# A change to a kernel

A Trainium2 kernel in raw Bass. Each change is traced through the code before it is run; then its result is given, and at the end why.

## The inputs

From the reference program:

~~~python
D_MODEL = 1024
BATCH = 1
SEQ = 1024
DEPTH = 2
DEC_BATCH = 8
DEC_SEQ = 4
PAST_LEN = 8192
PAGE_SIZE = 128
MIX_WIDTH = D_MODEL
MLA_DIM = MIX_WIDTH // 2
RWKV_DIM = MIX_WIDTH // 4
CONV_DIM = MIX_WIDTH - MLA_DIM - RWKV_DIM
MLA_HEADS = 8
MLA_V_DIM = MLA_DIM // MLA_HEADS
MLA_NOPE_DIM = 64
MLA_ROPE_DIM = 32
MLA_Q_RANK = 192
MLA_KV_RANK = 128
ROPE_THETA = 10000.0
ATTN_SCALE = (MLA_NOPE_DIM + MLA_ROPE_DIM) ** -0.5
Q_BLOCK = 128
RWKV_HEAD_DIM = 64
RWKV_HEADS = RWKV_DIM // RWKV_HEAD_DIM
DECAY_LORA = 64
ICLR_LORA = 64
GATE_LORA = 128
GN_EPS = 64e-5
CONV_WIDTH = 3
MLA_PROJ = MLA_Q_RANK + MLA_KV_RANK + MLA_ROPE_DIM
RWKV_PROJ = 3 * RWKV_DIM + DECAY_LORA + ICLR_LORA + GATE_LORA
CONV_PROJ = 3 * CONV_DIM
IN_COLS = MLA_PROJ + RWKV_PROJ + CONV_PROJ
N_GROUPS = 4
EXPERTS_PER_GROUP = 8
N_EXPERTS = N_GROUPS * EXPERTS_PER_GROUP
TOP_K = 2
EXPERT_FF = 256
MOE_BLOCK = 128
ALPHA = (2 * DEPTH) ** 0.25
BETA = (8 * DEPTH) ** -0.25
LN_EPS = 1e-5
RMS_EPS = 1e-6
~~~

The reference program's inputs, by name, type and shape:

~~~text
x_prompt: float32 [1, 1024, 1024]
x_sample: float32 [8, 4, 1024]
cache_ckv: float32 [2, 640, 128, 128]
cache_krope: float32 [2, 640, 128, 32]
state_wkv: float32 [2, 8, 4, 64, 64]
state_shift: float32 [2, 8, 1024]
state_conv: float32 [2, 8, 2, 256]
page_table: int32 [8, 64]
ln_in_g: float32 [1024]
ln_in_b: float32 [1024]
w_in: float32 [2, 1024, 2144]
g_qn: float32 [2, 192]
w_uq: float32 [2, 192, 8, 96]
g_kvn: float32 [2, 128]
w_uk: float32 [2, 128, 8, 64]
w_uv: float32 [2, 128, 8, 64]
mu_shift: float32 [2, 1024]
w0: float32 [2, 256]
w_decay: float32 [2, 64, 256]
a0: float32 [2, 256]
w_iclr: float32 [2, 64, 256]
w_gate_out: float32 [2, 128, 256]
k_k: float32 [2, 256]
k_a: float32 [2, 256]
r_k: float32 [2, 4, 64]
lnx_g: float32 [2, 256]
lnx_b: float32 [2, 256]
conv_w: float32 [2, 3, 256]
w_out: float32 [2, 1024, 1024]
ln1_g: float32 [2, 1024]
ln1_b: float32 [2, 1024]
w_group_router: float32 [2, 1024, 4]
b_group_router: float32 [2, 4]
w_expert_router: float32 [2, 1024, 32]
b_expert_router: float32 [2, 32]
w_exp_gate: float32 [2, 32, 1024, 256]
w_exp_up: float32 [2, 32, 1024, 256]
w_exp_down: float32 [2, 32, 256, 1024]
ln2_g: float32 [2, 1024]
ln2_b: float32 [2, 1024]
~~~

## The kernel

This version passes the check below. Parts that the changes do not touch are left out, as marked.

~~~python
from contextlib import ExitStack
import math
import numpy as np
import concourse.bass as bass
from concourse import mybir
F32 = mybir.dt.float32
I32 = mybir.dt.int32
ACT = mybir.ActivationFunctionType
ALU = mybir.AluOpType
AX = mybir.AxisListType
ds = bass.ds
L, D, P = 2, 1024, 128
SEQ, NB, NT = 1024, 8, 4
NPT = SEQ // P
# ... lines 15 to 131 left out
        self.sem, self.count, self.made = sem, {}, 0
# ... lines 133 to 136 left out
    def at(self, stage, step):
        return self.count[stage, step]
# ... lines 139 to 160 left out
DVE_S0 = ("2ssx 1sq1 1rr1 2sg 2kk 1sq2 1rr2 1off1 1off2 1off3 1wt 2rows 1vm 1u0 1um 2kkx 2logs 1y 1st0 1hnx 1conv 1z 1yn 2qn 2qr 2kk2 2rkv 2kn 2gramD 2gram23 2sq0 "
# ... lines 162 to 165 left out
DVE_SEAM = ("1off2 2sg 2ssx 2kk 1off3 1z 2rows 1wt 1u0 1st0 1conv 1u1 1st1 1y 2kkx 2logs 2qr 2kk2 2rkv").split()
# ... lines 167 to 171 left out
def plan(T):
    heads, three = range(NH), range(3)
    T["dve"].plan("init", ["zero", "idx"])
    for l in range(L + 1):
# ... lines 176 to 227 left out
        for i in range(NPT + 1):
            if i:
                two = i > 4
                pts = [[f"pt{h}.0"] + ([f"pt{h}.1"] if two else []) for h in heads]
                if i == NPT:
                    T["pe_b"].plan(("att", l, i - 1), ["s0"])
                    T["pe_b"].plan(("satt", l, i - 1), PE_SATT[-1:])
                T["pe_b"].plan(("att", l, i - 1), ["s0", "s1"][i == NPT:] + sum([pts[h] + ([f"s{h + 2}"] if h + 2 < NH else []) + ([f"pv{h // 2}"] if h % 2 else [])
# ... lines 236 to 240 left out
                T["act_b"].plan(("att", l, i - 1), begun + sum([([f"p{h + 1}"] if h + 1 < NH else []) + pts[h] for h in range(3, NH)], []) + ["R"])
                T["dve_b"].plan(("att", l, i - 1), [f"s{h}" for h in heads] + ["rden", "a"])
            if i < NPT:
                T["pe_b"].plan(("satt", l, i), PE_SATT if i + 1 < NPT else PE_SATT[:-1])
                T["act_b"].plan(("satt", l, i), ACT_SATT)
                T["dve_b"].plan(("satt", l, i), DVE_SATT)
# ... lines 247 to 273 left out
def build(nc, a, o, scratch):
    with ExitStack() as ctx:
        def sem(name):
            return ctx.enter_context(nc.semaphore(name))
        T = {n: Track(sem(n + "_done")) for n in "pe act dve pool pe_a act_a dve_a pool_a pe_b act_b dve_b pe_s act_s dve_s".split()}
        plan(T)
        pe_m, act_m, dve_m, pool_m, pe_a, act_a, dve_a, pool_a, pe_b, act_b, dve_b, pe_s, act_s, dve_s = T.values()
# ... lines 281 to 284 left out
        lnr_in, state_in, w_mix_in, window_in = (sem(n) for n in ("lnr_in", "state_in", "w_mix_in", "window_in"))
        w_in_s = [sem(f"w_in_s{j}") for j in range(5)]
        pd_out, pm_out = [sem(f"pd_out{u}") for u in four], [sem(f"pm_out{u}") for u in range(2)]
        xs_in, cv_in, row_in, rows_out, st_out = (sem(n) for n in ("xs_in", "cv_in", "row_in", "rows_out", "st_out"))
# ... lines 289 to 300 left out
        carry, xss, cvss, shp, cvs = sb("carry", [P, 16]), sb("xss", [P, 8, WS]), sb("cvss", [P, 6, WS]), sb("shp", [P, 8, WS]), sb("cvs", [P, 96])
# ... lines 302 to 405 left out
        def _(sp):
            def load_layer(l):
                if l:
# ... lines 409 to 412 left out
                    sp.wait_ge(dve_b.sem, dve_b.at(("att", l - 1, NPT - 1), "a"))
# ... lines 414 to 469 left out
            def load_conv(l, i):
                if i:
                    sp.wait_ge(dve_a.sem, dve_a.at(("a", l, i - 1), "conv"))
# ... lines 473 to 481 left out
            def begin_output(l):
# ... lines 483 to 486 left out
                for k in (0, 2, 4, 5):
                    load_w_out(l, k)
                sp.wait_ge(dve_a.sem, dve_a.at(("a", l, NPT - 1), "conv"))
                sp.dma_start(o["cv_p"][l], cvp[:, :, P:P + LEAD]).then_inc(cvp_out, 16)
                sp.wait_ge(pe_a.sem, pe_a.at(("a", l, NPT - 1), "st1"))
                sp.wait_ge(dve_a.sem, dve_a.at(("a", l, NPT - 1), "y"))
                for k in (3, 6, 7):
                    load_w_out(l, k)
                sp.wait_ge(cvp_out, 16 * (l + 1))
                load_w_out(l, 1)
                sp.dma_start(o["wkv_p"][l], ST[:].rearrange("p f v -> p (f v)")).then_inc(st_out, 16)
                sp.dma_start(o["sh_p"][l], carry[:, 8:16]).then_inc(st_out, 16)
            def load_w_out(l, k):
                sp.dma_start(w_out[:, k, :], a["w_out"][l][:, D * k:D * k + D]).then_inc(w_out_s[OUT_PLACE[k]], 16)
            def store_mixC(l, i):
                W = WS if i == NPT else P
                sp.wait_ge(act_a.sem, act_a.at(("a", l, i), "mixT"))
                sp.wait_ge(dve_a.sem, dve_a.at(("a", l, i), "conv"))
                sp.dma_start(mixed(i)[:, 4:8, :W], mixC[:, :, :W]).then_inc(mixC_out, 16)
            def store_mixA(l, i):
                sp.wait_ge(dve_b.sem, dve_b.at(("att", l, i), "a"))
                sp.dma_start(mixed(i)[:, 0:4, :], mixA[:]).then_inc(mixA_out, 16)
            def load_gu(l, e):
                sp.dma_start(wB[e % B_SLOTS][:, 0:4096], a["w_gu"][l * NE + e]).then_inc(guB_in[e % B_SLOTS], 16)
            def load_dn(l, e):
                sp.dma_start(wB[e % B_SLOTS][:, 4096:SLOT], a["w_dn"][l * NE + e]).then_inc(dnB_in[e % B_SLOTS], 16)
            def first_experts(l):
                sp.wait_ge(pe_b.sem, pe_b.at(("att", l, NPT - 1), "R"))
                sp.wait_ge(act_b.sem, act_b.at(("att", l, NPT - 1), "R"))
                sp.wait_ge(dve_b.sem, dve_b.at(("att", l, NPT - 1), "a"))
                sp.wait_ge(mixA_out, 16 * NPT * (l + 1))
                for e in three:
                    load_gu(l, e)
                    load_dn(l, e)
                sp.wait_ge(pe_m.sem, pe_m.at(("out", l, TILES - 1), "q1"))
                load_gu(l, 3)
                load_dn(l, 3)
                sp.wait_ge(pe_m.sem, pe_m.at(("lg", l, TILES - 1), "lg"))
                sp.wait_ge(x_out, 16 * TILES * (l + 1))
                load_gu(l, 4)
                load_dn(l, 4)
            def later_experts(l):
                for e in range(B_SLOTS, NE):
                    sp.wait_ge(pe_m.sem, pe_m.at(("moe", l), f"gu{e - B_SLOTS}"))
                    load_gu(l, e)
                    sp.wait_ge(pe_m.sem, pe_m.at(("moe", l), f"dn{e - B_SLOTS}"))
                    load_dn(l, e)
                    if e == 16 and l + 1 < L:
                        load_state(l + 1)
            sp.dma_start(cst[:], a["cst"]).then_inc(consts_in, 16)
            sp.dma_start(flat(pidx), a["pidx"]).then_inc(consts_in, 16)
            for l in range(L):
                if l == 0:
                    load_norm(0)
                    load_state(0)
                    load_w_in(0)
                    load_layer(0)
                for t in four:
                    store_rows_in(l, t)
                for f in range(NF):
                    store_feature(l, 0, f)
                if l == 0:
                    sp.wait_ge(dve_m.sem, dve_m.at("init", "zero"))
                    for q in range(2):
                        sp.dma_start(mixd[NPT][:, 512 * q:512 * q + 512], stage[4][:]).then_inc(zero_out, 16)
                    sp.dma_start(pd.rearrange("(f p) t -> p f t", p=P)[:, :, 0:LEAD], stage[4][:, 0:NF * LEAD].rearrange("p (f t) -> p f t", f=NF)).then_inc(zero_out, 16)
                for f in range(NF):
                    store_feature(l, 1, f)
                for t in range(4, TILES):
                    store_rows_in(l, t)
                if l == 0:
                    sp.wait_ge(zero_out, 48)
                load_tile(l, NPT)
                sp.dma_start(wukT, a["wukT"][l]).then_inc(window_in, 16)
                sp.dma_start(window[:], a["window"]).then_inc(window_in, 16)
                sp.dma_start(stS, a["stS"][l].rearrange("p (b f v) -> p b f v", b=NB, f=2)).then_inc(window_in, 16)
                for i in [NPT] + list(range(NPT)):
                    store_cache(l, i)
                    if i == NPT:
                        load_tile(l, 0)
# ... lines 567 to 579 stand in the diff
                        sp.dma_start(o["wkv_s"][l].rearrange("p (b f v) -> p b f v", b=NB, f=2), stS).then_inc(st_out, 16)
                        sp.dma_start(o["cv_s"][l], cvs[:]).then_inc(st_out, 16)
                sp.wait_ge(mixC_out, 16 * TILES * (l + 1))
                sp.wait_ge(pe_b.sem, pe_b.at(("satt", l, NB - 1), "v3"))
                sp.dma_start(lnr1[:], a["ln1"][l:l + 1].to_broadcast([P, 2 * D])).then_inc(ln1_in, 16)
                sp.dma_start(flat(wr), a["wr"][l]).then_inc(ln1_in, 16)
                for n, i in enumerate(OUT_ORDER):
                    u = n % 3
                    if n >= 3:
                        sp.wait_ge(pe_m.sem, pe_m.at(("out", l, n - 3), "q1"))
                    if n == 3:
                        sp.wait_ge(act_s.sem, act_s.at(("sfin", l), "a"))
                        sp.dma_start(mixed(NPT)[:, 0:4, :WS], mixAs[:]).then_inc(mixS_out, 16)
                    if i == NPT - 1:
                        store_mixA(l, NPT - 1)
                        sp.wait_ge(mixA_out, 16 * NPT * (l + 1))
                    if i == NPT:
                        sp.wait_ge(mixS_out, 16 * (l + 1))
                    if n == 1:
                        sp.wait_ge(st_out, 80 * (l + 1))
                    if n:
                        sp.dma_start(o_mixT[u][:], mixd[i]).then_inc(mixT_in[u], 16)
                    if n >= 3:
                        sp.wait_ge(dve_m.sem, dve_m.at(("out", l, n - 3), "x"))
                    sp.dma_start(o_h[u][:], y_dram[i * P:i * P + P]).then_inc(hx_in[u], 16)
                sp.dma_start(rcst[:], a["rcst"]).then_inc(rcst_in, 16)
                first_experts(l)
                later_experts(l)
                load_norm(l + 1)
                if l + 1 < L:
                    load_w_in(l + 1)
                    load_layer(l + 1)
            for u in three:
                sp.wait_ge(y_out[u], 16 * 3 * (L + 1))
            sp.wait_ge(rows_out, 32 * TILES * L)
            sp.wait_ge(st_out, 80 * L)
            sp.wait_ge(cvp_out, 16 * L)
        @block.gpsimd
        def _(pool):
            def rsqrt(x, shape):
                mh = cst[:shape[0], C_MH:C_MH + 1]
                return pool.tensor_tensor(x, x, mh.to_broadcast(shape), ALU.pow)
            def ln_root(stage):
                pool.wait_ge(dve_m.sem, dve_m.at(stage, "v"))
                rsqrt(lnt[:, stage[2] % 2, 2:3], [P, 1]).then_inc(pool_m.sem, pool_m.mark(stage, "rstd"))
            def row_root(l, i):
                W = WS if i == NPT else P
                k = ("a", l, i)
                pool.wait_ge(dve_a.sem, dve_a.at(k, "ssx"))
                rsqrt(ss[:W, 2:4], [W, 2]).then_inc(pool_a.sem, pool_a.mark(k, "rstd"))
            def key_root(l, i):
                W = WS if i == NPT else P
                k = ("a", l, i)
                pool.wait_ge(dve_a.sem, dve_a.at(k, "kkx"))
                rsqrt(gn[:W, 0:4], [W, 4]).then_inc(pool_a.sem, pool_a.mark(k, "kkn"))
            def head_root(l, i):
                W = WS if i == NPT else P
                k = ("a", l, i)
                pool.wait_ge(dve_a.sem, dve_a.at(k, "hnx"))
                rsqrt(gn[:W, 8:12], [W, 4]).then_inc(pool_a.sem, pool_a.mark(k, "hn"))
            def pages(l, b, g):
                u = g
                pool.indirect_dma_start(flat(ckvr[u]), None, a["cache_ckv"],
                                        bass.IndirectOffsetOnAxis(ap=pidx[:, l, 4 * b + g:4 * b + g + 1], axis=0)).then_inc(ckv_in[u], 16)
            def ropes(l, b, g):
                pool.indirect_dma_start(krr[g % 2][:], None, a["cache_kr"],
                                        bass.IndirectOffsetOnAxis(ap=pidx[:, l, 4 * b + g:4 * b + g + 1], axis=0)).then_inc(kr_in[g % 2], 16)
            def first_pages(l, b):
                for g in three:
                    if b:
                        pool.wait_ge(pe_b.sem, pe_b.at(("satt", l, b - 1), f"v{g}"))
                    pages(l, b, g)
                    if g < 2:
                        if b:
                            pool.wait_ge(dve_b.sem, dve_b.at(("satt", l, b - 1), f"r{g + 2}"))
                        ropes(l, b, g)
            def later_pages(l, b):
                k = ("satt", l, b)
                if b:
                    pool.wait_ge(pe_b.sem, pe_b.at(("att", l, b - 1), f"pt7.{int(b > 4)}"))
                pages(l, b, 3)
                pool.wait_ge(dve_b.sem, dve_b.at(k, "r0"))
                ropes(l, b, 2)
                pool.wait_ge(dve_b.sem, dve_b.at(k, "r1"))
# ... lines 664 to 727 left out
        def _(pe):
# ... lines 729 to 812 left out
            class Tile:
# ... lines 814 to 849 left out
                def mlaT(self):
# ... lines 851 to 855 left out
                    elif self.seam:
                        pe.wait_ge(dve_b.sem, dve_b.at(("satt", self.l, self.i - 1), "s3"))
# ... lines 858 to 1062 left out
                        y2 = Q[0][:WS, 64 * h:64 * h + 64]
                        mm(y2, gB[:WS, h, :WS], uu[:WS, 64 * h:64 * h + 64], True, False)
                        m = mm(y2, gK[:WS, h, :WS], tokm[:WS, f, s:s + 64], False, True)
                    self.done(m, "y2")
                def st_sample(self):
                    pe.wait_ge(dve_a.sem, dve_a.at(self.k, "um"))
                    self.done(self.state_part(2, um, False), "st0")
                def mixT(self):
                    W = self.W
                    pe.wait_ge(dve_a.sem, dve_a.at(self.k, "yn"))
                    last = self.i + 1 == NPT
                    if not last and not self.sample:
                        pe.wait_ge(act_b.sem, act_b.at(("att", self.l, self.i), f"pt5.{int(self.i >= 4)}"))
                    out = K[2] if last else Q[2]
                    for f in range(2):
                        m = tr(out[:, f * P:f * P + W], mix[:W, f * P:f * P + P], W)
                    self.done(m, "mixT")
            class Att:
                def __init__(self, l, i):
                    self.l, self.i, self.k, self.nk = l, i, ("att", l, i), i + 1
                def done(self, m, step):
                    m.then_inc(pe_b.sem, pe_b.mark(self.k, step))
                def s(self, h):
                    keys = self.nk * P
                    if h == 0:
                        pe.wait_ge(act_a.sem, act_a.at(("a", self.l, self.i), "kn"))
                        if self.i == 0:
                            pe.wait_ge(dve_a.sem, dve_a.at(("a", self.l, 0), "kn"))
                        pe.wait_ge(act_a.sem, act_a.at(("a", self.l, self.i), "qrT"))
                        if self.i + 1 < NPT:
                            pe.wait_ge(act_a.sem, act_a.at(("a", self.l, self.i + 1), "mlaT"))
                    if self.nk > 4 and h:
                        pe.wait_ge(dve_b.sem, dve_b.at(self.k, f"s{h - 1}"))
                    elif h >= 2:
                        pe.wait_ge(dve_b.sem, dve_b.at(self.k, f"s{h - 2}"))
                    for at in range(0, keys, 512):
                        n = min(512, keys - at)
                        dst = Q[at // 512 if self.nk > 4 else h % 2]
                        m = mm(dst[:, :n], qcat[self.i % 2][:, h, :], kcat[:, h, at:at + n], True, True)
                    self.done(m, f"s{h}")
                def pt(self, h, half):
                    if half and self.nk <= 4:
                        return
                    if half:
                        pe.wait_ge(act_b.sem, act_b.at(self.k, f"pt{h}.0"))
                    else:
                        pe.wait_ge(act_b.sem, act_b.at(self.k, f"p{h}"))
                        if h == 6 and self.i + 1 < NPT:
                            pe.wait_ge(act_a.sem, act_a.at(("a", self.l, self.i), "mixT"))
                        elif h:
                            pe.wait_ge(act_b.sem, act_b.at(self.k, f"pt{h - 1}.{int(self.nk > 4)}"))
                    for k in range(4 * half, min(self.nk, 4 * half + 4)):
                        m = tr(Q[2][:, k % 4 * P:k % 4 * P + P], S_sb[h % 2][:, k * P:k * P + P])
                    self.done(m, f"pt{h}.{half}")
                def pv(self, p):
                    if p == 0:
                        pe.wait_ge(dve_b.sem, dve_b.at(("satt", self.l, self.i), "o3"))
                    pe.wait_ge(act_b.sem, act_b.at(self.k, f"pt{2 * p + 1}.{int(self.nk > 4)}"))
                    for k in range(self.nk):
                        for a_ in range(2):
                            h = 2 * p + a_
                            m = mm(Q[3][64 * a_:64 * a_ + 64, p * P:p * P + P], vrow[:, k, 64 * h:64 * h + 64], PT[:, a_, k, :], k == 0, k == self.nk - 1)
                    self.done(m, f"pv{p}")
                def R(self):
                    pe.wait_ge(dve_b.sem, dve_b.at(self.k, "rden"))
                    for h in range(NH):
                        s = 64 * (h % 2)
                        m = mm(Q[0][s:s + 64, h // 2 * P:h // 2 * P + P], rden[:, h:h + 1].to_broadcast([P, 64]), ident, True, True)
                    self.done(m, "R")
            class Sample:
                def __init__(self, l, b):
                    self.l, self.b, self.k = l, b, ("satt", l, b)
                    self.n = l * NB + b
                def done(self, m, step):
                    m.then_inc(pe_b.sem, pe_b.mark(self.k, step))
                def keys(self, g):
                    gg, c = g // 4, g % 2
                    if g % 4 == 0:
                        pe.wait_ge(ckv_in[gg], 16 * (self.n + 1))
                    if g >= 2:
# ... lines 1143 to 1150 stand in the diff
                def scores(self, h):
                    gg, c = h // 2, h % 2
                    pe.wait_ge(act_b.sem, act_b.at(self.k, f"k{2 * h + 1}"))
                    if c == 0:
                        pe.wait_ge(dve_b.sem, dve_b.at(self.k, f"r{gg}"))
                        if gg:
                            pe.wait_ge(dve_b.sem, dve_b.at(self.k, f"s{gg - 1}"))
                        mm(Q[0], qrbd[:, self.b, :], krT4[gg % 2][:], True, False)
                    keys = kT[c][:].rearrange("p (v k) -> p v k", v=8)
                    for i in range(4):
                        r = slice(32 * i, 32 * i + 32)
                        m = mm(Q[0][r, 256 * c:256 * c + 256], qcurs[:, self.b, :], keys[:, :, r], False, True)
                    if c:
                        self.done(m, f"s{gg}")
                def both(self, h):
                    self.keys(2 * h)
                    self.keys(2 * h + 1)
                    if h:
                        self.scores(h - 1)
                def v(self, g):
                    out = Q[3][:, 256:384]
                    pe.wait_ge(dve_b.sem, dve_b.at(self.k, f"T{g}"))
                    if g:
                        pe.wait_ge(dve_b.sem, dve_b.at(self.k, f"o{g - 1}"))
                    for v in range(16):
                        r = slice(32 * (v % 4), 32 * (v % 4) + 32)
                        m = mm(out[r], pST[g % 2][:, 32 * v:32 * v + 32], ckvr[g][:, v, :], v < 4, v >= (12 if g else 13))
                    if g == 0:
                        m = mm(out[0:32], pnT[:], kvRs[:], False, True)
                    self.done(m, f"v{g}")
            class Nothing:
                def __init__(self, l):
                    self.att = Att(l, NPT - 1)
                def lora(self):
                    pass
                def mlaT(self):
                    pass
                def gate(self):
                    pass
                def kks(self):
                    pass
                def q(self):
                    pe.wait_ge(dve_b.sem, dve_b.at(("satt", self.att.l, NB - 1), "s3"))
                    self.att.s(0)
            def seam(y, b):
                y.lora()
                b.v(2)
                y.mlaT()
                y.gate()
                y.kks()
                y.q()
                b.v(3)
            def sample_tile(l):
                x = Tile(l, NPT)
                x.lora()
                x.mlaT()
                x.kks()
                x.q()
                x.kkb()
                x.qlat()
                x.qrT()
                x.tokm()
                x.gramD()
                x.gram23()
                x.new()
                x.sq(0)
                x.gram4()
                x.rr(0)
                x.sq(1)
                x.rr(1)
                x.sq(2)
                x.rr(2)
                x.off1()
                x.off2()
                x.mv()
                x.off3()
                x.wt()
            def first_slot(l):
                y, x, z, b = Tile(l, NPT), Tile(l, 0), Tile(l, 1), Sample(l, 0)
                y.u_sample()
# ... lines 1231 to 1368 left out
            def last_slot(l, w, t):
# ... lines 1370 to 1376 left out
                pe.wait_ge(dve_b.sem, dve_b.at(("satt", l, NB - 1), "o3"))
# ... lines 1378 to 1482 left out
        def _(act):
# ... lines 1484 to 1702 left out
            class Att:
                def __init__(self, l, i):
                    self.l, self.i, self.k, self.nk = l, i, ("att", l, i), i + 1
                def done(self, m, step):
                    m.then_inc(act_b.sem, act_b.mark(self.k, step))
                def p(self, h):
                    keys = self.nk * P
                    act.wait_ge(dve_b.sem, dve_b.at(self.k, f"s{h}"))
# ... lines 1711 to 1721 left out
            class Sample:
# ... lines 1723 to 1729 left out
                def exp(self, g):
                    b, p = self.b, pS[g % 2]
                    act.wait_ge(dve_b.sem, dve_b.at(self.k, f"m{g}"))
# ... lines 1733 to 1949 left out
        def _(dve):
# ... lines 1951 to 2042 left out
            class Tile:
# ... lines 2044 to 2265 left out
                def conv_sample(self):
# ... lines 2267 to 2284 left out
                    self.done(tt(mixC[:, 2:4, :W], cvy[:, :, :W], cvss[:, 0:2], ALU.mult), "conv")
# ... lines 2286 to 2291 left out
                def conv_rest(self):
# ... lines 2293 to 2300 left out
                    self.done(tt(mixC[:, 2:4], cvy, cvx[:, 0:2, LEAD:], ALU.mult), "conv")
# ... lines 2302 to 2345 left out
            class Att:
                def __init__(self, l, i):
                    self.l, self.i, self.k, self.nk = l, i, ("att", l, i), i + 1
                def s(self, h):
# ... lines 2350 to 2356 left out
                    dve.tensor_scalar(negm[:, h:h + 1], m8[:, h:h + 1], -SCALE, None, ALU.mult).then_inc(dve_b.sem, dve_b.mark(self.k, f"s{h}"))
                def rden(self):
                    dve.wait_ge(act_b.sem, act_b.at(self.k, f"p{NH - 1}"))
                    dve.reciprocal(rden[:], den[:]).then_inc(dve_b.sem, dve_b.mark(self.k, "rden"))
                def a(self):
                    dve.wait_ge(act_b.sem, act_b.at(self.k, "R"))
                    dve.wait_ge(mixA_out, 16 * (self.l * NPT + self.i))
                    tt(mixA[:].rearrange("p f t -> p (f t)"), Q[3], R_sb, ALU.mult).then_inc(dve_b.sem, dve_b.mark(self.k, "a"))
            class Sample:
                def __init__(self, l, b):
                    self.l, self.b, self.k = l, b, ("satt", l, b)
                def ropes(self, g):
# ... lines 2369 to 2373 left out
                    dve.transpose(krT4[g % 2][:], krr[g % 2][:]).then_inc(dve_b.sem, dve_b.mark(self.k, f"r{g}"))
                def s(self, g):
# ... lines 2376 to 2380 left out
                    dve.tensor_tensor_reduce(pS[g % 2], Q[0], window[:, 0:512], 1.0, LOW, ALU.add, ALU.max, smg[:, g, 0:1])\
                        .then_inc(dve_b.sem, dve_b.mark(self.k, f"s{g}"))
                def max(self, g):
# ... lines 2384 to 2394 left out
                    m.then_inc(dve_b.sem, dve_b.mark(self.k, f"m{g}"))
                def turned(self, g):
# ... lines 2397 to 2403 left out
                    dve.transpose(pST[g % 2], pS[g % 2]).then_inc(dve_b.sem, dve_b.mark(self.k, f"T{g}"))
                def o(self, g):
# ... lines 2406 to 2415 left out
                    m.then_inc(dve_b.sem, dve_b.mark(self.k, f"o{g}"))
# ... lines 2417 to 2907 left out
~~~

## The check

Each version is built for the chip and then run in the instruction-level simulator with its race detector on. The run must end, and the outputs must be finite and agree with the reference within bounds. A version can fail by a data race, a semaphore race, a deadlock, NaN or inf, wrong values, a read of memory that it has not written, or a refusal by the build. The simulator fills memory that was never written with NaN and refuses most reads of bytes that still belong to an earlier tile. The race detector takes semaphore waits and drains, with what follows from them, as order. Queue order serves between TensorE's matmuls and transposes, except in the row-tile case below; on another engine it does not order a compute instruction's write after an earlier compute instruction's read, whatever the distance. It also counts as data races, when nothing orders them, two engines on one PSUM bank and 32-partition quadrant, reads included; two matmuls from different row tiles of one tiling mode into one bank and quadrant; and two Pool instructions in which different Q7 cores both read or both write the same 16 partitions, the cores being counted from each operand's start partition. A wait on an engine's compute instruction covers its earlier compute instructions. Most reads of SBUF or PSUM bytes last written under another tensor's name are refused, padding included.

## Change 1, to the kernel above

~~~diff
--- before.py
+++ after.py
@@ -567,13 +567,15 @@
                         load_conv(l, 0)
                     elif i + 1 < NPT:
                         load_tile(l, i + 1)
+                    if i < NPT:
+                        store_mixC(l, i - 1 if i else NPT)
                     if 0 < i < NPT:
                         store_mixA(l, i - 1)
                     if i + 1 < NPT:
                         load_conv(l, i + 1)
                     if i == NPT - 1:
                         begin_output(l)
-                    store_mixC(l, i)
+                        store_mixC(l, i)
                     if i == NPT:
                         sp.wait_ge(dve_a.sem, dve_a.at(("a", l, NPT), "st0"))
                         sp.dma_start(o["sh_s"][l], shp[:].rearrange("p f t -> p (f t)")).then_inc(st_out, 16)
@@ -1143,8 +1145,6 @@
                         pe.wait_ge(act_b.sem, act_b.at(self.k, f"k{g - 2}"))
                     elif self.b == 0:
                         pe.wait_ge(act_a.sem, act_a.at(("a", self.l, NPT), "mixT"))
-                    else:
-                        pe.wait_ge(dve_b.sem, dve_b.at(("att", self.l, self.b - 1), "a"))
                     for j in range(4):
                         m = tr(Q[1 + c][:, P * j:P * j + P], ckvr[gg][:, 4 * (g % 4) + j, :])
                     self.done(m, f"k{g}")
~~~

### Trace

1. Hunk by hunk.
 - SP loop: `store_mixC(l, i)` leaves the end of each trip. Trip i < NPT now stores tile i-1 (NPT when i is 0), and trip 7 also stores tile 7. Touched: `mixC`, `mixd`, `mixC_out`, and the SP waits on act_a "mixT" and dve_a "conv".
 - PE `Sample.keys`, g < 2, b > 0: the wait on dve_b ("att", b-1) "a" goes. Touched: `Q[1]`, `Q[2]`, and the ACT key copies into `kT`.

2. Store count. The trips are NPT, 0, 1 ... 7. Stores: none in trip NPT, tile NPT in trip 0, tiles 0 to 6 in trips 1 to 7, then tile 7. That is 9 stores, so `sp.wait_ge(mixC_out, 16 * TILES * (l + 1))` is still met, in the same order of tiles.

3. Can SP block itself? `load_conv(l, i + 1)` waits for conv of tile i, and that conv must not overwrite `mixC` before tile i-1 is stored. In trip 0 the store of NPT precedes `load_conv(l, 1)`. In trip 4 the store of tile 3 precedes `load_conv(l, 5)`. In trip 7 tile 6 is stored before `begin_output`, which waits for conv 7. `load_tile(l, i + 1)` now precedes the store of i-1. Its waits are left out, but conv comes late in a tile's DVE list, and conv i-1 needs only store i-2, issued a trip earlier. No cycle appears in the printed lines.

4. Waits that moved. The old trip NPT ran `sp.wait_ge(dve_a.sem, dve_a.at(("a", l, i), "conv"))` and the mixT wait inside `store_mixC(l, NPT)` before the three sample outputs. The new trip NPT has only `sp.wait_ge(dve_a.sem, dve_a.at(("a", l, NPT), "st0"))`, then `sh_s` from `shp`, `wkv_s` from `stS` and `cv_s` from `cvs`. Does st0 cover everything those read?

5. Order on DVE. The first-slot list `DVE_S0` holds "1um", the step that `st_sample` waits for, so its tile 1 is the sample tile. It reads "1y 1st0 1hnx 1conv". A wait on st0 covers earlier DVE work only; hnx and conv come after it. For `stS`, the state product, st0 is the proper producer.

6. Who writes `cvs`? It is [P, 96], matching 6 features × 8 sequences × 2 lead columns, beside `cvss` [P, 6, WS]. Its natural writer is `conv_sample`, whose body (2267 to 2284) is left out and whose last line signals "conv". If the writer is there, the `cv_s` DMA can start once st0 is counted, while DVE is still at hnx or in conv. No other wait stands between: `load_conv(l, 0)` has i = 0, so its printed conv wait is skipped, and the later `store_mixC(l, NPT)` in trip 0 follows the DMA in SP's program. DMAs are launched by SP without regard to DVE progress; the Trainium skill's DMA page says that any semaphore wait is on the issuing sequencer before dispatch. Nothing printed then orders the DMA read against the DVE write.

7. PE wait, bank `Q[1]`. Its last attention readers are the DVE `s{h}` steps. `R` on PE waits for "rden", which the plan puts after all `s{h}`; and by the plan the att b-1 steps precede satt b. Ordered without "a".

8. Bank `Q[2]`. ACT reads it for pt7; `pv(3)` waits for that pt7 count. ACT's read of tile mixT is covered by `pt(6)`, which waits for act_a "mixT". Closed.

9. Banks `Q[0]` and `Q[3]`. `scores(0)` waits for act_b "k1", after ACT's R, and for "r0". `v(0)` waits for dve_b "T0", which follows "a" in the dve_b plan, so DVE's read of `Q[3]` is over. Closed.

10. SBUF side of "a". DVE reads `R_sb` there. ACT may now write `kT` for sample b sooner. Whether `R_sb` shares bytes with `kT` is in left-out lines, so this stays an open secondary risk.

11. Weighing. The strongest finding is the `cv_s` DMA, which lost its conv wait: `cvs` is read after st0 while the sample conv comes later on DVE. It is met in layer 0, in the first trip. The missing order exists on every schedule, given the writer in step 6. The unordered pair is what the detector should report. The forecast is a data race on `cvs`.

Verdict before the run: it fails with a data race (chance of passing: 14 in 100).

### Result

The version failed with a data race.

~~~text
RaceCondition: Single-core race (core 0)
WRITE(cvs) without proper synchronization with prior op READ(cvs) that updates st_out to 48, but this WRITE only waited on st_out >= 0. The prior op is SDMA packets on HWDGE queue of SP (qSPDynamicHW) engines 0,1,2,3,4,5,6,7,8,9,10,11,12,13,14,15 (#71 on engine 0).
Prior Instruction I-178 :  SP DMACopy out=[dt.float32@out_cv_s_set:[[96, 128], [1, 96]]] in=[dt.float32@cvs_set:[[96, 128], [1, 96]]] queue=qSPDynamicHW mode=Copy oob_is_err=True cce_op=AluOpType.bypass single_packet=False ant_dge_precooked=True  update:S[st_out]+=16
Current Instruction I-27902 : DVE TensorTensor wait:S[state_in]>=64 out=[dt.float32@cvs_set+2:[[96, 128], [6, 8], [1, 4]]] in=[dt.float32@cvss_set+128:[[192, 128], [1, 32]], dt.float32@cvss_set+64:[[192, 128], [1, 32]]] op=AluOpType.mult 
~~~

## Trying a fix

Step 6 found it: prior I-178 is the `cv_s` read of `cvs`, third sample output, bringing `st_out` to 3 × 16 = 48. DVE's I-27902 writes `cvs`, waiting for `state_in` >= 64 only. SP must again await the sample "conv" before these outputs.

~~~diff
--- before.py
+++ after.py
@@ -579,4 +579,5 @@
                     if i == NPT:
                         sp.wait_ge(dve_a.sem, dve_a.at(("a", l, NPT), "st0"))
+                        sp.wait_ge(dve_a.sem, dve_a.at(("a", l, NPT), "conv"))
                         sp.dma_start(o["sh_s"][l], shp[:].rearrange("p f t -> p (f t)")).then_inc(st_out, 16)
                         sp.dma_start(o["wkv_s"][l].rearrange("p (b f v) -> p b f v", b=NB, f=2), stS).then_inc(st_out, 16)
~~~

The conv count puts the `cvs` write before the DMA, and `shp` and `stS` get the same later point. The kernel before the change waited for this conv in the same trip, so no new cycle is likely, and no count changes. The moved mixT wait stays out. Remaining risks are an order that only mixT gave, and the removed "a" wait in `keys`, whose effect on `R_sb` or on earlier DVE reads of `Q[1]` and `Q[2]` lies partly in left-out lines. Chance of passing: 69 in 100.

The patched version passed the check.

The pass confirms the added "conv" wait and shows no second fault in the check; the patched version was not run on a chip. The patch cures the fault. "before these outputs" asks too much: only the `cv_s` read of `cvs` was shown to need it. `sh_s` and `wkv_s` now wait as well and give up an overlap with hnx and conv. The moved mixC stores and PE's removed "a" wait stay.

## Why change 1 failed

The rule is from the check: semaphore waits and drains, with what follows from them, make the order. Before the change, `store_mixC(l, NPT)` stood ahead of these DMAs, and its "conv" wait ordered the DVE write before the read; the change moved that wait to trip 0. By the Trainium skill's DMA page, the wait happens on the issuing sequencer before dispatch. On a chip the DMA could therefore copy old `cvs` bytes to the output.

The trace in hindsight. The forecast was right, and for the right cause. Steps 4 to 6 decided it. One count is not borne out. Step 6 says "6 features × 8 sequences × 2 lead columns"; the message shows `[6, 8], [1, 4]` from offset 2, so each sequence likely has 6 columns (2 lead, 4 tokens), and 2 features × 8 × 6 = 96. The writer rested on the left-out body of `conv_sample`; the message confirms a DVE write fed from `cvss`. Step 10's doubt about `R_sb` and `kT` is settled for the check, since the patched version also runs without PE's wait on "a". It is no second fault there.

To carry over. When a store that carries semaphore waits is moved later in a queue, list each DMA that used to follow it and check that the waits still ahead of it, with what follows from them, cover the last writer of its source. A wait on an engine's compute step covers that step, the engine's earlier compute steps and what follows from the waits before it, but not the engine's later steps.
